# A change to a kernel

A Trainium2 kernel in raw Bass. Each change is traced through the code before it is run; then its result is given, and at the end why.

## The inputs

From the reference program:

~~~python
D_MODEL = 1024
BATCH = 1
SEQ = 256
DEPTH = 2
GRID_W = 64
CTX_LEN = 256
EPS = 1e-6
N_BRANCH = 4
BRANCH_W = 512
POOL_GROUPS = 4
POOL_GC = BRANCH_W // POOL_GROUPS
POOL_WINDOWS = (2, 4, 8, 16)
DIFF_HEADS = 4
DIFF_DH = 64
DIFF_DV = BRANCH_W // DIFF_HEADS
DIFF_QBLOCK = 128
ROPE_BASE = 10000.0
SGU_GROUPS = 4
SGU_GC = BRANCH_W // SGU_GROUPS
SGU_CHUNK = 128
NA_HEADS = 8
NA_DH = BRANCH_W // NA_HEADS
NA_WIN_R = 8
NA_WIN_C = 16
N_EXPERTS = 16
EC_CAPACITY = 2
D_EXPERT = 1024
COL_SIZES = (
    DIFF_HEADS * 2 * DIFF_DH,
    BRANCH_W,
    BRANCH_W,
    BRANCH_W,
    DIFF_HEADS * 2 * DIFF_DH,
    BRANCH_W,
    BRANCH_W,
    BRANCH_W,
    BRANCH_W,
    N_BRANCH * D_MODEL,
)
KV_COLS = sum(COL_SIZES[:4])
IN_COLS = sum(COL_SIZES)
kernel_name = "hybrid_gated_branch_dit_block"
_drawn_inputs = setup_inputs
def setup_inputs(seed: int = 0) -> dict:
    key = jax.random.key(seed)
    ks = jax.random.split(key, 24)
    nrm = lambda k, shape, s: jax.random.normal(k, shape, jnp.float32) * s
    D, L, E, F = D_MODEL, DEPTH, N_EXPERTS, D_EXPERT
    return {
        'x': nrm(ks[0], (BATCH, SEQ, D), 1.0),
        'c': nrm(ks[1], (BATCH, D), 1.0),
        'ctx': nrm(ks[2], (BATCH, CTX_LEN, D), 1.0),
        'c_ctx': nrm(ks[3], (D,), 1.0),
        'w_mod': nrm(ks[4], (L, D, 6 * D), 0.5 * D ** -0.5),
        'b_mod': nrm(ks[5], (L, 6 * D), 0.02),
        'norm1_g': 1.0 + nrm(ks[6], (L, D), 0.02),
        'norm2_g': 1.0 + nrm(ks[7], (L, D), 0.02),
        'w_in': nrm(ks[8], (L, D, IN_COLS), D ** -0.5),
        'pool_w': nrm(ks[9], (L, POOL_GROUPS, POOL_GC, POOL_GC), POOL_GC ** -0.5),
        'pool_scale': 1.0 + nrm(ks[10], (L, BRANCH_W), 0.1),
        'diff_lambda': nrm(ks[11], (L, 4, DIFF_DH), 0.1),
        'diff_subln_g': 1.0 + nrm(ks[12], (L, DIFF_DV), 0.02),
        'sgu_norm_g': 1.0 + nrm(ks[13], (L, BRANCH_W), 0.02),
        'sgu_w': nrm(ks[14], (L, SGU_GROUPS, SGU_CHUNK, SGU_CHUNK), SGU_CHUNK ** -0.5),
        'sgu_b': 1.0 + nrm(ks[15], (L, SGU_GROUPS, SGU_CHUNK), 0.1),
        'na_rpb': nrm(ks[16], (L, NA_HEADS, 2 * NA_WIN_R - 1, 2 * NA_WIN_C - 1), 0.1),
        'w_br': nrm(ks[17], (L, N_BRANCH, BRANCH_W, D), BRANCH_W ** -0.5),
        'w_out': nrm(ks[18], (L, D, D), D ** -0.5),
        'router_w': nrm(ks[19], (L, D, E), D ** -0.5),
        'moe_w1': nrm(ks[20], (L, E, D, F), D ** -0.5),
        'moe_w3': nrm(ks[21], (L, E, D, F), D ** -0.5),
        'moe_w2': nrm(ks[22], (L, E, F, D), F ** -0.5),
        'final_g': 1.0 + nrm(ks[23], (D,), 0.02),
    }
def setup_inputs(seed=0):
    import zlib
    import numpy as np
    out = dict(_drawn_inputs(seed))
    spreads = {}
    factors = {'norm1_g': 5.33,
     'norm2_g': 5.848,
     'diff_lambda': 3.451,
     'diff_subln_g': 8.0,
     'sgu_norm_g': 8.0,
     'sgu_b': 3.22,
     'na_rpb': 8.0,
     'final_g': 2.908}
    for name, (base, spread) in spreads.items():
        noise = np.random.default_rng([zlib.crc32(name.encode()), seed]).standard_normal(out[name].shape)
        drawn = base * np.exp(spread * noise) if base else spread * noise
        out[name] = __import__('jax').numpy.asarray(drawn.astype(out[name].dtype))
    for name, factor in factors.items():
        out[name] = (out[name] * factor).astype(out[name].dtype)
    return out
~~~

## The kernel

This version passes the check below. Parts that the changes do not touch are left out, as marked.

~~~python
import math
from contextlib import ExitStack
import numpy as np
import concourse.bass as bass
from concourse import mybir
D = 1024
T = 256
L = 2
GRID_W = 64
NBR = 4
E = 16
CAP = 2 * T // E
# ... lines 13 to 16 left out
KD = D // 128
MQ = 256
PQ = D // MQ
NEG = -1.0e30
NSLOT = 6
ESLOT = 6
EARLY_SLOTS = 3
EXTRA = (2, 3)
GROUPS = [("su", "f", 3584), ("sv", "t", 4096), ("pz", "f", 3072), ("dk", "f", 0), ("dv", "t", 512),
# ... lines 26 to 30 left out
NW = 4 * len(GROUPS)
NC_ALL = NW + NBR * KD + KD
MERGE_ORDER = (0, 2, 1, 3)
# ... lines 34 to 77 left out
        self.sem, self.per_layer = sem, per_layer
    def at(self, layer, count):
        return self.sem, sum(self.per_layer[:layer]) + count
# ... lines 81 to 127 left out
def tr_units(l):
    blocks = attention_blocks(l)
    nb = len(blocks)
    units = []
    for i in range(attention_slots(l)):
        if i >= 7 and (i - 7) % 4 == 0 and (i - 7) // 4 < nb // 8:
            units.append(dict(kind="o", g=(i - 7) // 4, by="act", slot=i))
        if 0 <= i - 1 < nb:
            units.append(dict(kind="p", b=i - 1, a=0, by="act", slot=i))
            if blocks[i - 1][0] == "na":
                units.append(dict(kind="p", b=i - 1, a=1, by="dve", slot=i))
    for t, u in enumerate(units):
        u["t"] = t
# ... lines 141 to 150 stand in the diff
    steps = []
    for n in range(2 * half):
        u = dict(n=n, p=n // KD, v=n % KD, att=[], mod=[])
# ... lines 154 to 160 stand in the diff
        steps.append(u)
    return steps
def unit_events(u):
    mods = [("mod", m) for m in u["mod"]]
    events = [("gates", 0)] + mods[:-1] + [("gates", 1)] + mods[-1:] + [("proj", None)]
    n, k, order = len(u["att"]), len(events), []
    for i, e in enumerate(events):
        order.append(e)
        order += [("att", u["att"][j]) for j in range(n) if (j + 1) * k // n - 1 == i]
    return order
def paired(v, k):
    return v.rearrange("t (j p r) -> t j r p", p=128, r=4)[:, k // 4, k % 4, :]
def build(nc, A, out):
# ... lines 174 to 179 left out
    with ctx:
        def sb(name, shape, dt=f32, where=ctx):
            return where.enter_context(nc.sbuf_tensor(name, shape, dt))
        def signal(name, *per_layer):
            return Signal(ctx.enter_context(nc.semaphore(name)), list(per_layer))
        def counter(name):
            return ctx.enter_context(nc.semaphore(name))
        ring_par = sb("ring_par", [128, 8192])
        ring = ring_par[:, 0:NSLOT * 1024].rearrange("p (a b) -> p a b", a=NSLOT)
# ... lines 189 to 193 left out
            arena_r = sb("arena_r", [128, 8, 2048], f32r, rounded)
            nab_r = sb("nab_r", [128, 8 * 6 * GRID_W], f32r, rounded)
# ... lines 196 to 221 left out
        PS = ctx.enter_context(nc.psum_tensor("PS", [128, 8, 512], f32))
# ... lines 223 to 227 left out
            return arena[:, i:i + n, :].rearrange("p a b -> p (a b)")
        region = {nm: unit_of(i).rearrange("p (a b) -> p a b", a=4)
                  for nm, i in (("pz", 0), ("dq", 1), ("su", 2), ("nq", 3), ("sv", 3), ("dk", 4), ("nk", 5),
# ... lines 231 to 240 stand in the diff
        htmp = unit_of(6).rearrange("p (a b) -> p a b", a=4)
        g2r = unit_of(7)[:, 0:D]
        xn = work[:, 0:8, :].rearrange("p (m a) b -> p m (a b)", m=4)
# ... lines 244 to 247 left out
        espace = [unit_of(0, 2), unit_of(2, 2), unit_of(4, 2), e_wr[:, :, :].rearrange("p a b -> p (a b)"),
                  e_h[:, 0:2, :].rearrange("p a b -> p (a b)"), e_h[:, 2:4, :].rearrange("p a b -> p (a b)")]
        xspace = [ring_par[:, 0:4096], ring_par[:, 4096:8192], x_work[:, 2 * D:2 * D + 4096]]
# ... lines 251 to 268 left out
        half = small[:, 12:16]
# ... lines 270 to 280 left out
        at = work[:, 4:6, :]
        on = work[:, 6, :]
# ... lines 283 to 286 left out
        loaded = [counter(f"slot_loaded{i}") for i in range(NSLOT)]
        late_loaded = [counter(f"late_loaded{i}") for i in range(KD - NSLOT)]
# ... lines 289 to 295 stand in the diff
        par_loaded = [counter(f"par_loaded{l}") for l in range(L)]
        bias_loaded = counter("bias_loaded")
        gate_bias_loaded = [counter(f"gate_bias_loaded{l}") for l in range(L)]
        bias_masked = signal("bias_masked", 1, 1)
        half_ready = counter("half_ready")
        cond_ready = counter("cond_ready")
        MOD0 = 2
        MODS = [len(mod_steps(l)[0]) + len(mod_steps(l)[1]) + len(late_mod(l)) for l in range(L)]
        MS = [MOD0 + MODS[0], MODS[1]]
        mod_step = signal("mod_step", *[KD * n for n in MS])
# ... lines 306 to 332 left out
        WU = [w_units(l) for l in range(L)]
# ... lines 334 to 336 left out
        w_dve = signal("w_dve", *[n["dve"] for _, n in WU])
# ... lines 338 to 346 left out
        BL = [attention_blocks(l) for l in range(L)]
        NB = [len(b) for b in BL]
        TU = [tr_units(l) for l in range(L)]
        scores = signal("scores", *NB)
# ... lines 351 to 354 left out
        at_act = signal("at_act", *[n["act"] for _, n in TU])
        at_dve = signal("at_dve", *[n["dve"] for _, n in TU])
        pv = signal("pv", *NB)
        NG = [n // 4 for n in NB]
        o_square = signal("o_square", *[n // 2 for n in NG])
        o_ss = signal("o_ss", *[n // 2 for n in NG])
        o_rstd = signal("o_rstd", *[n // 2 for n in NG])
        o_norm = signal("o_norm", *NG)
        NM = NBR * KD
        projs = signal("projs", NM, NM)
        sigs = signal("sigs", NM, NM)
# ... lines 366 to 375 stand in the diff
        mix_sum = signal("mix_sum", *[2 * n for n in NT])
        mix_gated = signal("mix_gated", *[2 * n for n in NT])
# ... lines 378 to 398 left out
        GE = [128 // (CAP * streams(l)) for l in range(L)]
# ... lines 400 to 427 left out
        def e_place(l, n, first):
            if first and ESLOT <= n < ESLOT + EXTRA[l]:
                return n - ESLOT, None, None
            if not first or n >= ESLOT:
                n -= EXTRA[l]
            return None, n % ESLOT, n // ESLOT
        def uses(l, s):
            return len(range(s, 6 * E - EXTRA[l], ESLOT))
        def in_halves(l, s):
            return sum(e_place(l, 5 * GE[l] + g, False)[1] == s for g in range(GE[l]))
        def loaded_before(l, s):
            return sum(uses(m, s) - in_halves(m, s) for m in range(l))
        def freed_before(l, s):
            return sum(uses(m, s) + 1 for m in range(l))
        MERGE = [merge_steps(l) for l in range(L)]
        items, item_at = [], {}
        def item(kind, l, idx, release):
# ... lines 445 to 453 stand in the diff
            for k in range(KD):
                mod_item(0, n, k)
        for l in range(L):
            for q in range(NW + 2):
                item("chunk", l, q, w_lo.at(l, q + 1))
            done = MOD0 if l == 0 else 0
            for u in MERGE[l]:
                for m_, k in u["mod"][:-1]:
                    mod_item(l, done + m_, k)
                item("chunk", l, NW + u["n"] + 2, w_lo.at(l, NW + u["n"] + 3))
# ... lines 464 to 470 stand in the diff
                for k in range(NSLOT):
                    mod_item(l, done + MODS[l] - 1, k)
        def mod_of(l, n):
# ... lines 474 to 477 left out
            first, second = mod_steps(l)
            return (first + second + late_mod(l))[n]
# ... lines 480 to 485 left out
            order = tr_banks(l)
            return [(s, kp, order.index((s, kp))) for kp in range(4) for s in range(2)]
# ... lines 488 to 494 stand in the diff
            return 2 * NT[l] - 4
        def comb_bank(l, j, h):
# ... lines 497 to 506 left out
        def _(sync):
# ... lines 508 to 513 left out
            def load_items(lo, hi):
                for n in range(lo, hi):
                    kind, l, idx, _ = items[n]
                    if n >= NSLOT:
                        sync.wait_ge(*items[n - NSLOT][3])
                    dst = ring[:, n % NSLOT, :]
                    if kind == "mod":
                        ml, part = mod_of(l, idx // KD)
                        src = w_mod_v[ml, :, idx % KD, part * D:(part + 1) * D]
                    elif kind == "br":
                        p, v = idx // KD, idx % KD
                        src = w_br_v[l, MERGE_ORDER[p], :, :, v * 128:(v + 1) * 128]
                        dst = dst[:, 0:512].rearrange("p (k n) -> p k n", k=4)
                    elif idx < NW:
                        _, form, c = GROUPS[idx // 4]
                        ch = idx % 4
                        if form == "f":
                            src = w_in_v[l, :, :, c + ch * 128:c + (ch + 1) * 128]
                            dst = dst.rearrange("p (k n) -> p k n", k=KD)
                        else:
                            src = w_in_v[l, :, 2 * ch:2 * ch + 2, c:c + 512]
                            dst = dst.rearrange("p (k n) -> p k n", k=2)
                    elif idx < NW + NM:
                        n_ = idx - NW
                        c = GATE_COL + MERGE_ORDER[n_ // KD] * D + (n_ % KD) * 128
                        src = w_in_v[l, :, :, c:c + 128]
                        dst = dst.rearrange("p (k n) -> p k n", k=KD)
                    else:
                        src = w_out_v[l, idx - NW - NM]
                    sync.dma_start(dst, src).then_inc(loaded[n % NSLOT], 16)
                    if n in gates_out:
                        store_gates(*gates_out[n])
                    if n in gates_back:
                        spread_gates(*gates_back[n])
            def load_late(l):
                sync.wait_ge(*projs.at(l, NM))
                ml, part = mod_of(l, MS[l] - 1)
                for k in range(NSLOT, KD):
                    sync.dma_start(late_w[:, k - NSLOT, :],
                                   w_mod_v[ml, :, k, part * D:(part + 1) * D]).then_inc(late_loaded[k - NSLOT], 16)
            def store_gates(l, n):
                ml, part = mod_of(l, n)
                sync.wait_ge(*mod_part.at(l, n + 1))
                for s in range(streams(ml)):
                    sync.dma_start(gate_store[ml, part // 3, s, :, :], modp[s::32, n % 2, :]).then_inc(gate_stored.sem, 16)
            def spread_gates(l, n):
                ml, part = mod_of(l, n)
# ... lines 561 to 566 stand in the diff
                    if part == 2:
                        sync.dma_start(g1b[:, s, :], row(s, 128)).then_inc(gate_loaded.sem, 16)
                    else:
                        n_ = 128 // NS
                        sync.dma_start(g2r[s * n_:(s + 1) * n_, :], row(s, n_)).then_inc(gate_loaded.sem, 16)
            gates_out, gates_back = {}, {}
            for n, (kind, l, idx, _) in enumerate(items):
                if kind == "mod" and idx % KD == KD - 1 and mod_of(l, idx // KD)[1] % 3 == 2:
                    end = max(m for m, it in enumerate(items) if it[1] == l)
# ... lines 576 to 586 left out
            for l in range(L):
                end = max(n for n, it in enumerate(items) if it[1] == l) + 1
                late = end - NSLOT * len(late_mod(l))
                load_items(at_item, late)
                at_item = end
                G = GE[l]
# ... lines 593 to 595 left out
                def load_slot(i, n, first):
                    _, s, turn = e_place(l, n, first)
                    sync.wait_ge(e_freed[s], i * G + (freed_before(l, s) + 1 + turn))
                    sync.dma_start(espace[s], rows_of(i, n)).then_inc(e_loaded[s], 16)
                def load_extra(n):
                    e = n - ESLOT
                    if e == 0:
                        for m in range(end - NSLOT, end):
                            sync.wait_ge(*items[m][3])
                    elif e == 1:
                        sync.wait_ge(*shift_logits.at(l, 1))
                    else:
                        sync.wait_ge(*pv.at(l, NB[l]))
                        sync.wait_ge(*m_lo.at(l, KD))
                    sync.dma_start(xspace[e], rows_of(0, n)).then_inc(extra_loaded[e], 16)
                def load_last():
                    for g0 in range(0, G, 2):
                        for hh in range(2):
                            for g in (g0, g0 + 1):
                                n = 5 * G + g
                                _, s, turn = e_place(l, n, False)
                                if hh == 0:
# ... lines 618 to 640 stand in the diff
                    for n in range(6 * G):
                        load_slot(i, n, False)
                for n in range(5 * G):
                    load_slot(NP[l] - 1, n, False)
                load_last()
                sync.wait_ge(extra_used, sum(EXTRA[:l + 1]))
            sync.wait_ge(e_freed[3], freed_before(L, 3))
            sync.dma_start(fin_gain, A["final_g"]).then_inc(consts_loaded, 16)
            out_v = out.rearrange("o (m p) d -> p (o m) d", p=128)
            for m in range(2):
                sync.wait_ge(fin_act, m + 1)
                sync.wait_ge(fin_dve, m + 1)
                sync.dma_start(out_v[:, m, :], fin_out[:, m * D:(m + 1) * D]).then_inc(out_stored, 16)
            sync.wait_ge(out_stored, 32)
        @block.tensor
        def _(pe):
            def mm(o, a, b, first, last):
                return nc.tensor.matmul(o, a, b, start=first, stop=last)
            def take(key):
                slot, use = item_at[key]
                pe.wait_ge(loaded[slot], 16 * (use + 1))
                return ring[:, slot, :]
            def three(o, wh, wl, ah, al, first, last, weights_move):
                if weights_move:
                    mm(o, ah, wh, first, False)
                    mm(o, ah, wl, False, False)
                    return mm(o, al, wh, False, last)
                mm(o, wh, ah, first, False)
                mm(o, wh, al, False, False)
                return mm(o, wl, ah, False, last)
            def mod_post(l, n):
# ... lines 672 to 682 left out
                elif part % 3 == 1 or (l == 0 and n < MOD0):
                    i.then_inc(mod_cols.sem, 1)
            def mod_chunk(l, n, k):
# ... lines 686 to 692 stand in the diff
                        pe.wait_ge(*mod_part.at(l, n))
                    if l == 0 and n == MOD0:
                        pe.wait_ge(*mod_ready.at(0, 1))
# ... lines 696 to 699 left out
                for j in range(PQ):
                    if mod_of(l, n)[1] in (3, 4):
                        dst = o[32 * j:32 * j + 32, :].rearrange("q (p c) -> q p c", c=2)
                        src = by_fours[:, j // 2, j % 2, :, :]
                    else:
                        dst, src = o[32 * j:32 * j + 32, :], w[:, j * MQ:(j + 1) * MQ]
                    i = nc.tensor.matmul(dst, cond[:, k, :], src,
                                         start=(k == 0), stop=(k == KD - 1),
                                         tile_position=(0, 32 * j), skip_group_check=True)
# ... lines 709 to 729 left out
            for l in range(L):
                NS = streams(l)
# ... lines 732 to 736 left out
                def free(bank):
                    if bank in held:
                        o = held[bank]
                        pe.wait_ge(*own(o, w_act, w_dve).at(l, o["nth"]))
# ... lines 741 to 821 left out
                def values(b):
# ... lines 823 to 825 left out
                    if b % 4 == 0 and g >= 1:
                        pe.wait_ge(*o_norm.at(l, g))
                    mine = [u for u in tr if u["kind"] == "p" and u["b"] == b]
                    for u in mine:
                        pe.wait_ge(*own(u, at_act, at_dve).at(l, u["nth"]))
# ... lines 831 to 842 left out
                    i.then_inc(pv.sem, 1)
                def turn_out(u):
                    pe.wait_ge(*o_norm.at(l, u["g"] + 1))
# ... lines 846 to 850 left out
                def attention(slot):
                    if slot == 0:
                        pe.wait_ge(*w_act.at(l, counts["act"]))
                        pe.wait_ge(*w_dve.at(l, counts["dve"]))
# ... lines 855 to 865 left out
                for u in MERGE[l]:
                    n, j, v = u["n"], NW + u["n"], u["v"]
                    for what, arg in unit_events(u):
                        if what == "gates":
# ... lines 870 to 873 left out
                            for k in range(arg * KD // 2, (arg + 1) * KD // 2):
                                i = three(PS[:, 5, 0:tok], wr[:, j % 2, 0, k * 128:(k + 1) * 128],
                                          wr[:, j % 2, 1, k * 128:(k + 1) * 128], hTr[:, 0, k, 0:tok],
                                          hTr[:, 1, k, 0:tok], k == 0, k == KD - 1, False)
                            if arg == 1:
                                i.then_inc(chunk_sum.sem, 1)
                        elif what == "proj":
# ... lines 881 to 897 stand in the diff
                            attention(arg)
                        else:
                            m_, k = arg
# ... lines 901 to 903 left out
                pe.wait_ge(*projs.at(l, NM))
                pe.wait_ge(*pv.at(l, nb))
                for s in range(EARLY_SLOTS):
                    pe.sem_inc(e_freed[s], 1)
                def output(k, m):
                    j = NW + NM + k
                    for n in range(2):
                        if k == 0 and 2 * m + n == 6:
                            pe.wait_ge(*gated.at(l, NM))
# ... lines 913 to 919 left out
                for k in range(KD - 2):
                    pe.wait_ge(*w_lo.at(l, NW + NM + k + 1))
# ... lines 922 to 924 left out
                pe.wait_ge(*w_lo.at(l, NW + NM + KD - 1))
# ... lines 926 to 928 left out
                pe.wait_ge(*w_lo.at(l, NW + NM + KD))
# ... lines 930 to 937 left out
                for s in range(EARLY_SLOTS, ESLOT):
                    pe.sem_inc(e_freed[s], 1)
# ... lines 940 to 1004 left out
                def gather(i):
                    when(sel_ready, NS, NS, i)
                    for h in range(2):
                        for j in range(2):
                            for s in range(NS):
                                m = 2 * s + j
                                ins = nc.tensor.matmul(PS[s * W:(s + 1) * W, 6 + h, :], selp[:, m * W:(m + 1) * W],
                                                       xn[:, at_tile(m), h * 512:(h + 1) * 512], start=(j == 0), stop=(j == 1),
                                                       tile_position=(0, s * W))
                        ins.then_inc(gathered.sem, 1)
                def turn_tokens(i):
                    for bk, copied in enumerate((tok_act, tok_dve)):
                        when(copied, 1, 1, i)
                        for k4 in range(4):
                            ins = nc.tensor.transpose(PS[:, 2 + bk, k4 * 128:(k4 + 1) * 128],
                                                      paired(toks, 4 * bk + k4), ident)
                        ins.then_inc(xs_made.sem, 1)
                def turn_weights(i):
                    when(selg_ready, NS, NS, i)
                    for j in range(2):
                        ins = nc.tensor.transpose(PS[:, 6, j * 128:(j + 1) * 128], selg[:, j, :], ident)
                    ins.then_inc(combT_made.sem, 1)
                def turn_hidden(i):
                    when(hid_ready, 2, 2, i)
                    for bk in range(2):
                        for k4 in range(4):
                            k = 4 * bk + k4
                            ins = nc.tensor.transpose(PS[:, bk, k4 * 128:(k4 + 1) * 128],
                                                      paired(hid, k), ident)
                        ins.then_inc(hidT_made.sem, 1)
                def expert(i, first, last, w, between=None):
                    bank, done_ = ((0, h1_sum), (2, h3_sum), (4, y_sum))[w]
                    src = xsT if w < 2 else hidT
                    n = 2 * G * w
                    for j in range(2):
# ... lines 1040 to 1067 stand in the diff
                    extra, s, _ = e_place(l, n - 1, first)
                    pe.sem_inc(e_freed[s] if extra is None else extra_used, 1)
                def combine(i, j):
                    when(combT_ready, 1, 1, i)
                    for h in range(2):
                        if j == 0:
                            when(y_ready, 2, h + 1, i)
                        elif NS == 2:
# ... lines 1076 to 1108 left out
        def _(act):
# ... lines 1110 to 1113 left out
            def high(l, j):
# ... lines 1115 to 1117 left out
                act.wait_ge(loaded[slot], 16 * (use + 1))
# ... lines 1119 to 1167 left out
            for l in range(L):
                NS = streams(l)
# ... lines 1170 to 1177 left out
                for u in units:
# ... lines 1179 to 1197 left out
                    if u["name"] in ("su", "sv"):
                        nc.scalar.activation(o, bank[:, 0:w], ACT.Gelu_apprx_tanh).then_inc(w_act.sem, 1)
# ... lines 1200 to 1202 left out
                    elif u["name"] == "dq":
                        nc.scalar.activation(o, bank[:, 0:w], ACT.Copy, scale=0.125).then_inc(w_act.sem, 1)
                    else:
                        nc.scalar.activation(o, bank[:, 0:w], ACT.Copy).then_inc(w_act.sem, 1)
                blocks, nb = BL[l], NB[l]
                tr, tr_n = TU[l]
                def attention(i_):
                    for u in tr:
                        if u["slot"] == i_ and u["kind"] == "o":
# ... lines 1212 to 1214 left out
                            nc.scalar.activation(region["dq"][:, :, s * T + qt * 128:s * T + (qt + 1) * 128],
                                                 PS[:, 2 + u["t"] % 2, :].rearrange("p (a b) -> p a b", a=4),
                                                 ACT.Copy, scale=subg).then_inc(at_act.sem, 1)
                    if i_ < nb:
# ... lines 1219 to 1224 left out
                        for a in range(2):
                            ins = nc.scalar.activation(p_t[:, i_ % 2, a, 0:nk], PS[:, a, 0:nk], ACT.Exp,
                                                       bias=nmx[:, i_ % 2, a:a + 1],
                                                       accum_out=rs[:, i_ % 2, a:a + 1])
                        ins.then_inc(exps.sem, 1)
                    for u in tr:
                        if u["slot"] == i_ and u["by"] == "act" and u["kind"] == "p":
# ... lines 1232 to 1235 left out
                            if readers:
                                act.wait_ge(*pv.at(l, readers[-1] + 1))
                            nc.scalar.activation(at[:, u["t"] % 2, 0:nkt * 128], PS[:, 2 + u["t"] % 2, 0:nkt * 128],
                                                 ACT.Copy).then_inc(at_act.sem, 1)
                    g = (i_ - 5) // 4
                    if (i_ - 5) % 4 == 0 and 0 <= g < NG[l] and blocks[4 * g][0] == "diff":
                        act.wait_ge(*pv.at(l, 4 * g + 4))
# ... lines 1243 to 1245 left out
                    elif (i_ - 5) % 4 == 0 and 0 <= g < NG[l]:
                        _, s, qt, _ = blocks[4 * g]
                        act.wait_ge(*pv.at(l, 4 * g + 4))
                        nc.scalar.activation(region["nq"][:, :, s * T + qt * 128:s * T + (qt + 1) * 128],
# ... lines 1250 to 1259 stand in the diff
                    if n >= NM:
# ... lines 1261 to 1276 stand in the diff
                            act.wait_ge(*chunk_sum.at(l, NW + n + 1))
                            if n >= 2:
                                act.wait_ge(*merged.at(l, n - 1))
# ... lines 1280 to 1289 stand in the diff
                    nc.scalar.activation(hTr[:, 0, k, 0:tok], mT[l][:, k, :], ACT.Copy, scale=0.5).then_inc(m_hi.sem, 1)
                if l == 0:
# ... lines 1292 to 1294 left out
                for k in range(2, KD):
                    high(l, NW + NM + k)
                def turned_copy(m):
                    act.wait_ge(*turned_x.at(l, 2 * m + 1))
                    nc.scalar.activation(xT[:, at_tile(m), 0:512], PS[:, 2 * m, :], ACT.Copy).then_inc(turned_act.sem, 1)
# ... lines 1300 to 1309 left out
                nc.scalar.activation(rconst[:, 0:NT[l], :], PS[:, 0, 0:rows].rearrange("p (m e) -> p m e", e=2 * E),
                                     ACT.Copy).then_inc(shift_copied.sem, 1)
# ... lines 1312 to 1323 left out
                def token_copy(i):
                    when(gathered, 2, 1, i)
                    nc.scalar.activation(toks[:, 0:512], PS[:, 6, :], ACT.Copy).then_inc(tok_act.sem, 1)
                def pack(i, last):
# ... lines 1328 to 1338 left out
                    nc.scalar.activation(combT[:, :, :].rearrange("p a b -> p (a b)"), PS[:, 6, 0:256],
                                         ACT.Copy).then_inc(combT_ready.sem, 1)
# ... lines 1341 to 1351 left out
        def _(pool):
# ... lines 1353 to 1378 left out
            for l in range(L):
                NS = streams(l)
# ... lines 1381 to 1436 left out
        def _(dve):
# ... lines 1438 to 1521 left out
            for l in range(L):
                NS = streams(l)
# ... lines 1524 to 1601 left out
                def probabilities(i_):
                    g = (i_ - 6) // 4
                    if (i_ - 6) % 4 == 0 and 0 <= g < NG[l] and blocks[4 * g][0] == "diff":
                        dve.wait_ge(*o_rstd.at(l, g + 1))
                        nc.vector.tensor_tensor(on.rearrange("p (a b) -> p a b", a=4),
                                                PS[:, 4, :].rearrange("p (a b) -> p a b", a=4),
                                                orstd.unsqueeze(2).broadcast_to([128, 4, 128]), ALU.mult)\
                            .then_inc(o_norm.sem, 1)
                    b = i_ - 1
                    if 0 <= b < nb:
# ... lines 1612 to 1623 left out
                        else:
                            r_ = rr[:, b % 2, 0:2]
                            step(nc.vector.reciprocal(r_, rs[:, b % 2, :]))
                            for a in range(2):
                                ins = nc.vector.tensor_scalar(p_t[:, b % 2, a, 0:nk], p_t[:, b % 2, a, 0:nk], r_[:, a:a + 1],
                                                              None, ALU.mult)
                            ins.then_inc(probs.sem, 1)
                def attention(i_):
                    if i_ < nb:
                        kind, s, qt, h = blocks[i_]
                        nk = 2 * T if s == 0 else T
                        dve.wait_ge(*scores.at(l, i_ + 1))
# ... lines 1636 to 1644 left out
                    for u in tr:
# ... lines 1646 to 1649 left out
                        dve.wait_ge(*pv.at(l, u["b"]))
# ... lines 1651 to 1653 left out
                    if (i_ - 5) % 4 == 0 and 0 <= g < NG[l] and blocks[4 * g][0] == "diff":
                        if g >= 1:
                            t_o = [u["t"] for u in tr if u["kind"] == "o" and u["g"] == g - 1][0]
                            dve.wait_ge(*tr_made.at(l, t_o + 1))
                        dve.wait_ge(*o_square.at(l, g + 1))
                        nc.vector.reduce_sum(oss, on.rearrange("p (a b) -> p a b", a=4), axis=AX.X)\
# ... lines 1660 to 1666 stand in the diff
                def projection_low(n):
# ... lines 1668 to 1675 stand in the diff
                    dve.wait_ge(*m_hi.at(l, k + 1))
                    nc.vector.scalar_tensor_tensor(out=hTr[:, 1, k, 0:tok], in0=mT[l][:, k, :], scalar=0.5,
                                                   in1=hTr[:, 0, k, 0:tok].bitcast(f32), op0=ALU.mult,
                                                   op1=ALU.subtract).then_inc(m_lo.sem, 1)
# ... lines 1680 to 1690 stand in the diff
                            attention(arg)
                        elif what == "proj":
                            if n == NM - 1:
# ... lines 1694 to 1696 left out
                            dve.wait_ge(*projs.at(l, n + 1))
                            first = u["p"] == 0
                            dst = mT[l][:, v, :] if first else sgt[:, n % 2, 0:tok]
# ... lines 1700 to 1708 left out
                        elif what == "mod":
                            m_, k = arg
                            if k == 0 and m_ == len(mod_steps(l)[0]):
                                mod_columns(l, l, 1, 3 if l == 0 else 1)
                                if l + 1 < L:
                                    mod_columns(l, l + 1, 0, 3)
# ... lines 1715 to 1724 stand in the diff
                    low(l, NW + NM + k)
                dve.wait_ge(*mod_ready.at(*MODULATED[2 + l]))
                rw = par[:, P_RW:P_RW + KD * E].rearrange("p (k e) -> p k e", k=KD)
                for s in range(NS):
                    ins = nc.vector.tensor_tensor(rwm[:, s, 0:KD * E].rearrange("p (k e) -> p k e", k=KD), rw, modA[:, 1, s, :].unsqueeze(2).broadcast_to([128, KD, E]),
                                                  ALU.mult)
                ins.then_inc(rw_scaled.sem, 1)
# ... lines 1732 to 1773 left out
                ins.then_inc(aff_ready.sem, 1)
                RE = NS * E
# ... lines 1776 to 1928 left out
~~~

## The check

Each version is built for the chip and then run in the instruction-level simulator with its race detector on. The run must end, and the outputs must be finite and agree with the reference within bounds. A version can fail by a data race, a semaphore race, a deadlock, NaN or inf, wrong values, a read of memory that it has not written, or a refusal by the build. The simulator fills memory that was never written with NaN and refuses most reads of bytes that still belong to an earlier tile.

## Change 1, to the kernel above

~~~diff
--- before.py
+++ after.py
@@ -141,10 +141,10 @@
     return by_engine(units)
 def mod_steps(l):
     first = [(l, 3), (l, 4)] + ([(l + 1, 0), (l + 1, 1)] if l + 1 < L else [])
-    second = [(l, 2)] if l == 0 else [(l, 2), (l, 5)]
+    second = [(l, 2)]
     return first, second
 def late_mod(l):
-    return [(l, 5)] if l == 0 else []
+    return [(l, 5)]
 def merge_steps(l):
     first, second = mod_steps(l)
     half, slots = NBR * KD // 2, attention_slots(l)
@@ -154,7 +154,7 @@
         if n < half:
             u["att"] = list(range(n * slots // half, (n + 1) * slots // half))
         todo, start, at_ = (first, 0, n) if n < half else (second, len(first), n - half)
-        spread = half if n < half else half * len(second) // 2
+        spread = half if n < half else half // 2
         u["mod"] = [(start + t // KD, t % KD)
                     for t in range(at_ * KD * len(todo) // spread, (at_ + 1) * KD * len(todo) // spread)
                     if t < KD * len(todo)]
@@ -231,10 +231,11 @@
                                 ("dv", 6), ("nv", 7))}
         branches = unit_of(0, 4).rearrange("p (i k t) -> p i k t", i=NBR, k=4)
         nab = nab_all[:, :].rearrange("p (h n) -> p h n", h=8)
-        split_hi = {1: 4, 3: 5}
+        split_hi = {2: 4, 1: 5, 3: 4}
         br_hi_of = {i: arena_r[:, u, :].rearrange("p (k t) -> p k t", k=4) for i, u in split_hi.items()}
         br_lo_of = {i: arena_r[:, i, :].rearrange("p (k t) -> p k t", k=4) for i in split_hi}
-        wbr = nab_r[:, 0:2048].rearrange("p (a b c) -> p a b c", a=2, b=2)
+        wbr_early = arena_r[:, 6, :].rearrange("p (a b c) -> p a b c", a=2, b=2)
+        wbr_late = nab_r[:, 0:2048].rearrange("p (a b c) -> p a b c", a=2, b=2)
         x_flat = x[:, :, :].rearrange("p a b -> p (a b)")
         mT = [x_flat[:, :].rearrange("p (k t) -> p k t", k=KD), x_flat[:, 2 * D:].rearrange("p (k t) -> p k t", k=KD)]
         g1b = unit_of(6).rearrange("p (a b) -> p a b", a=2)
@@ -289,7 +290,7 @@
         e_loaded = [counter(f"expert_loaded{i}") for i in range(ESLOT)]
         e_freed = [counter(f"expert_freed{i}") for i in range(ESLOT)]
         extra_loaded = [counter(f"extra_loaded{i}") for i in range(max(EXTRA))]
-        last_loaded = [counter(f"last_loaded{i}") for i in range(2)]
+        last_loaded = [counter(f"last_loaded{i}") for i in range(4)]
         extra_used = counter("extra_used")
         consts_loaded = counter("consts_loaded")
         x_loaded = counter("x_loaded")
@@ -366,10 +367,11 @@
         gated = signal("gated", NM, NM)
         merged = signal("merged", NM, NM)
         HALF = NM // 2
-        branch_hi = signal("branch_hi", 8, 8)
-        branch_lo = signal("branch_lo", 8, 8)
-        wbr_hi = signal("wbr_hi", NM - HALF, NM - HALF)
-        wbr_lo = signal("wbr_lo", NM - HALF, NM - HALF)
+        SPLIT = KD
+        branch_hi = signal("branch_hi", 12, 12)
+        branch_lo = signal("branch_lo", 12, 12)
+        wbr_hi = signal("wbr_hi", NM - SPLIT, NM - SPLIT)
+        wbr_lo = signal("wbr_lo", NM - SPLIT, NM - SPLIT)
         m_hi = signal("m_hi", KD, KD)
         m_lo = signal("m_lo", KD, KD)
         x_back = counter("x_back")
@@ -445,9 +447,11 @@
             item_at[kind, l, idx] = (len(items) % NSLOT, len(items) // NSLOT)
             items.append((kind, l, idx, release))
         def branch_items(n):
-            if n < HALF - 1:
+            if n < SPLIT - 1:
                 return [n]
-            return [n, n + 1] if n == HALF - 1 else [m for m in (n + 1,) if m < NM]
+            return [n, n + 1] if n == SPLIT - 1 else [m for m in (n + 1,) if m < NM]
+        def wbr(n):
+            return (wbr_early if n < HALF else wbr_late)[:, n % 2, :, :]
         def mod_item(l, n, k):
             item("mod", l, KD * n + k, mod_step.at(l, KD * n + k + 1))
         for n in range(MOD0):
@@ -464,7 +468,7 @@
                 for m_, k in u["mod"][-1:]:
                     mod_item(l, done + m_, k)
                 for n in branch_items(u["n"]):
-                    item("br", l, n, projs.at(l, n + 1) if n < HALF else wbr_lo.at(l, n - HALF + 1))
+                    item("br", l, n, projs.at(l, n + 1) if n < SPLIT else wbr_lo.at(l, n - SPLIT + 1))
             for k in range(2, KD):
                 item("chunk", l, NW + NM + k, w_lo.at(l, NW + NM + k + 1))
             for n in range(len(late_mod(l))):
@@ -488,7 +492,7 @@
         def mod_bank(l, n):
             if l == 0 and n < MOD0:
                 return 6
-            return 5 if l == 0 and n == MS[0] - 1 else 7
+            return 5 if n == MS[l] - 1 else 7
         def logits_bank(l):
             return 2 if NT[l] == 4 else 4
         def pool_adds(l):
@@ -561,6 +565,7 @@
                 NS = streams(ml)
                 sync.wait_ge(*gate_stored.at(l, 16 * NS * (1 + part // 3)))
                 sync.wait_ge(*pv.at(l, NB[l]))
+                sync.wait_ge(*projs.at(l, HALF))
                 def row(s, copies):
                     return gate_store[ml, part // 3, s, :, :].rearrange("j n -> (j n)").partition_broadcast(copies)
                 for s in range(NS):
@@ -618,23 +623,19 @@
                                     sync.wait_ge(e_freed[s], (NP[l] - 1) * G + (freed_before(l, s) + 1 + turn))
                                 cols_ = slice(hh * 2048, (hh + 1) * 2048)
                                 sync.dma_start(espace[s][:, cols_], rows_of(NP[l] - 1, n)[:, cols_])\
-                                    .then_inc(last_loaded[hh], 16)
+                                    .then_inc(last_loaded[g0 + hh], 16)
                 for n in range(EARLY_SLOTS):
                     load_slot(0, n, True)
-                if late < end:
-                    load_items(late, end)
-                    load_late(l)
-                else:
+                if EXTRA[l] > 2:
                     load_extra(ESLOT + 2)
-                    load_extra(ESLOT)
+                load_items(late, end)
+                load_late(l)
                 for n in range(EARLY_SLOTS, ESLOT):
                     load_slot(0, n, True)
-                if late < end:
-                    load_extra(ESLOT)
+                load_extra(ESLOT)
                 load_extra(ESLOT + 1)
-                if late < end:
-                    store_gates(l, MS[l] - 1)
-                    spread_gates(l, MS[l] - 1)
+                store_gates(l, MS[l] - 1)
+                spread_gates(l, MS[l] - 1)
                 for n in range(ESLOT + EXTRA[l], 6 * G):
                     load_slot(0, n, True)
                 with sync.Fori(1, NP[l] - 1) as i:
@@ -686,7 +687,7 @@
                 if ("mod", l, KD * n + k) in item_at:
                     w = take(("mod", l, KD * n + k))
                 else:
-                    pe.wait_ge(late_loaded[k - NSLOT], 16)
+                    pe.wait_ge(late_loaded[k - NSLOT], 16 * (l + 1))
                     w = late_w[:, k - NSLOT, :]
                 if k == 0:
                     if n:
@@ -881,17 +882,17 @@
                             if n:
                                 pe.wait_ge(*gated.at(l, n))
                             b = MERGE_ORDER[u["p"]]
-                            if n < HALF:
+                            if n < SPLIT:
                                 br = take(("br", l, n))
                             else:
-                                pe.wait_ge(*wbr_lo.at(l, n - HALF + 1))
-                                pe.wait_ge(*branch_lo.at(l, 4 * (u["p"] - 1)))
+                                pe.wait_ge(*wbr_lo.at(l, n - SPLIT + 1))
+                                pe.wait_ge(*branch_lo.at(l, 4 * u["p"]))
                             for k in range(4):
                                 c = slice(k * 128, (k + 1) * 128)
-                                if n < HALF:
+                                if n < SPLIT:
                                     i = mm(PS[:, 6, 0:tok], br[:, c], branches[:, b, k, 0:tok], k == 0, k == 3)
                                 else:
-                                    i = three(PS[:, 6, 0:tok], wbr[:, n % 2, 0, c], wbr[:, n % 2, 1, c],
+                                    i = three(PS[:, 6, 0:tok], wbr(n)[:, 0, c], wbr(n)[:, 1, c],
                                               br_hi_of[b][:, k, 0:tok], br_lo_of[b][:, k, 0:tok], k == 0, k == 3, False)
                             i.then_inc(projs.sem, 1)
                         elif what == "att":
@@ -1040,28 +1041,29 @@
                         if j == 1 and between is not None:
                             between()
                         halves = last and w == 2 and j == 1
-                        for g in range(G):
-                            extra, s, turn_ = e_place(l, n + g, first)
-                            if extra is not None:
-                                pe.wait_ge(extra_loaded[extra], 16 * (1 if extra >= EXTRA[0] else l + 1))
-                            elif not halves:
-                                pe.wait_ge(e_loaded[s], i * (16 * G) + 16 * (loaded_before(l, s) + turn_ + 1))
-                        for kk in range(4):
-                            k = 4 * j + kk
-                            if halves and kk % 2 == 0:
-                                pe.wait_ge(last_loaded[kk // 2], 16 * sum(GE[:l + 1]))
-                            for h in range(2):
-                                for g in range(G):
-                                    extra, s, _ = e_place(l, n + g, first)
-                                    space = espace[s] if extra is None else xspace[extra]
-                                    for st in range(NS):
-                                        r = st * W + g * CAP
-                                        ins = nc.tensor.matmul(
-                                            PS[r:r + CAP, bank + h, :], src[:, k, r:r + CAP],
-                                            space[:, kk * D + h * 512:kk * D + (h + 1) * 512],
-                                            start=(k == 0), stop=(k == KD - 1), tile_position=(0, r))
-                                    if kk == 3 and h == 1 and not (j == 1 and g == G - 1):
-                                        ins.then_inc(e_freed[s] if extra is None else extra_used, 1)
+                        for two in range(0, G, 2):
+                            for g in (two, two + 1):
+                                extra, s, turn_ = e_place(l, n + g, first)
+                                if extra is not None:
+                                    pe.wait_ge(extra_loaded[extra], 16 * (1 if extra >= EXTRA[0] else l + 1))
+                                elif not halves:
+                                    pe.wait_ge(e_loaded[s], i * (16 * G) + 16 * (loaded_before(l, s) + turn_ + 1))
+                            for kk in range(4):
+                                k = 4 * j + kk
+                                if halves and kk % 2 == 0:
+                                    pe.wait_ge(last_loaded[two + kk // 2], 32 * sum(G_ > two for G_ in GE[:l + 1]))
+                                for h in range(2):
+                                    for g in (two, two + 1):
+                                        extra, s, _ = e_place(l, n + g, first)
+                                        space = espace[s] if extra is None else xspace[extra]
+                                        for st in range(NS):
+                                            r = st * W + g * CAP
+                                            ins = nc.tensor.matmul(
+                                                PS[r:r + CAP, bank + h, :], src[:, k, r:r + CAP],
+                                                space[:, kk * D + h * 512:kk * D + (h + 1) * 512],
+                                                start=(k == 0), stop=(k == KD - 1), tile_position=(0, r))
+                                        if kk == 3 and h == 1 and not (j == 1 and g == G - 1):
+                                            ins.then_inc(e_freed[s] if extra is None else extra_used, 1)
                         n += G
                     ins.then_inc(done_.sem, 1)
                     when(done_, 1, 1, i)
@@ -1250,10 +1252,16 @@
                                              PS[:, 4, :].rearrange("p (a b) -> p a b", a=4)[:, :, ::-1], ACT.Copy)\
                             .then_inc(o_norm.sem, 1)
                 def branch_high(t):
-                    b, k = MERGE_ORDER[2 + t // 4], t % 4
-                    act.wait_ge(*pv.at(l, nb))
-                    act.wait_ge(*at_act.at(l, tr_n["act"]))
-                    act.wait_ge(*o_norm.at(l, NG[l]))
+                    b, k = MERGE_ORDER[1 + t // 4], t % 4
+                    if t < 4:
+                        act.wait_ge(*w_dve.at(l, counts["dve"]))
+                        act.wait_ge(*scores.at(l, nb // 2))
+                    else:
+                        act.wait_ge(*pv.at(l, nb))
+                        act.wait_ge(*at_act.at(l, tr_n["act"]))
+                        act.wait_ge(*o_norm.at(l, NG[l]))
+                        if t >= 8:
+                            act.wait_ge(*projs.at(l, HALF))
                     nc.scalar.activation(br_hi_of[b][:, k, 0:tok], branches[:, b, k, 0:tok], ACT.Copy)\
                         .then_inc(branch_hi.sem, 1)
                 def projection_high(n):
@@ -1261,16 +1269,18 @@
                         return
                     slot, use = item_at["br", l, n]
                     act.wait_ge(loaded[slot], 16 * (use + 1))
-                    if n >= HALF + 2:
+                    if n >= SPLIT + 2:
                         act.wait_ge(*projs.at(l, n - 1))
-                    nc.scalar.activation(wbr[:, n % 2, 0, :], ring[:, slot, 0:512], ACT.Copy).then_inc(wbr_hi.sem, 1)
+                    act.wait_ge(*pv.at(l, nb // 2 if n < HALF else nb))
+                    nc.scalar.activation(wbr(n)[:, 0, :], ring[:, slot, 0:512], ACT.Copy).then_inc(wbr_hi.sem, 1)
                 for u in MERGE[l]:
                     n = u["n"]
                     if n == HALF:
-                        for t in range(4):
+                        for t in range(4, 8):
                             branch_high(t)
-                        projection_high(HALF)
-                    for what, arg in unit_events(u):
+                    for e, (what, arg) in enumerate(unit_events(u)):
+                        if n == SPLIT - 1 and e < 4:
+                            branch_high(e)
                         if what == "att":
                             attention(arg)
                         elif what == "gates" and arg == 1:
@@ -1280,10 +1290,10 @@
                             nc.scalar.activation(sgt[:, n % 2, 0:tok], PS[:, 5, 0:tok], ACT.Tanh, scale=0.5)\
                                 .then_inc(sigs.sem, 1)
                             high(l, NW + n + 2)
-                    if n >= HALF:
+                    if n >= SPLIT - 1:
                         projection_high(n + 1)
                     if HALF <= n < HALF + 4:
-                        branch_high(4 + n - HALF)
+                        branch_high(8 + n - HALF)
                 for k in range(KD):
                     act.wait_ge(*merged.at(l, NM - KD + k + 1))
                     act.wait_ge(*chunk_sum.at(l, NW + NM))
@@ -1660,7 +1670,7 @@
                             .then_inc(o_ss.sem, 1)
                 done = MOD0 if l == 0 else 0
                 def branch_low(t):
-                    b, k = MERGE_ORDER[2 + t // 4], t % 4
+                    b, k = MERGE_ORDER[1 + t // 4], t % 4
                     dve.wait_ge(*branch_hi.at(l, t + 1))
                     nc.vector.tensor_tensor(br_lo_of[b][:, k, 0:tok], branches[:, b, k, 0:tok],
                                             br_hi_of[b][:, k, 0:tok].bitcast(f32), ALU.subtract).then_inc(branch_lo.sem, 1)
@@ -1668,8 +1678,8 @@
                     if n >= NM:
                         return
                     slot, _ = item_at["br", l, n]
-                    dve.wait_ge(*wbr_hi.at(l, n - HALF + 1))
-                    nc.vector.tensor_tensor(wbr[:, n % 2, 1, :], ring[:, slot, 0:512], wbr[:, n % 2, 0, :].bitcast(f32),
+                    dve.wait_ge(*wbr_hi.at(l, n - SPLIT + 1))
+                    nc.vector.tensor_tensor(wbr(n)[:, 1, :], ring[:, slot, 0:512], wbr(n)[:, 0, :].bitcast(f32),
                                             ALU.subtract).then_inc(wbr_lo.sem, 1)
                 EARLY = 4
                 def merged_low(k):
@@ -1680,11 +1690,12 @@
                 for u in MERGE[l]:
                     n, v = u["n"], u["v"]
                     if n == HALF:
-                        for t in range(4):
+                        for t in range(4, 8):
                             branch_low(t)
-                        projection_low(HALF)
                     events = unit_events(u)
-                    for (what, arg), after in zip(events, events[1:] + [(None, None)]):
+                    for e, ((what, arg), after) in enumerate(zip(events, events[1:] + [(None, None)])):
+                        if n == SPLIT - 1 and e < 4:
+                            branch_low(e)
                         if after[0] == "att":
                             probabilities(after[1])
                         if what == "att":
@@ -1715,10 +1726,10 @@
                             if k == KD - 1:
                                 mod_out(l, done + m_)
                     low(l, NW + n + 2)
-                    if n >= HALF:
+                    if n >= SPLIT - 1:
                         projection_low(n + 1)
                     if HALF <= n < HALF + 4:
-                        branch_low(4 + n - HALF)
+                        branch_low(8 + n - HALF)
                 for k in range(EARLY, KD):
                     merged_low(k)
                 for k in range(2, KD):
~~~

### Trace

1. The hunks, in order.
- `mod_steps`/`late_mod`: part 5 of layer 1 moves from `second` to the late group. `merge_steps`: `spread` becomes 8 in the second half.
- `split_hi` gains branch 2 (hi in arena unit 4), and branch 3 moves from unit 5 to 4. `wbr` becomes `wbr_early` (unit 6) and `wbr_late` (`nab_r`).
- `last_loaded` grows to 4. SPLIT = 8; `branch_hi`/`branch_lo` count 12, `wbr_hi`/`wbr_lo` count 24.
- `branch_items` and the releases of `br` items pivot on SPLIT. `mod_bank` gives bank 5 to the late part of both layers.
- `spread_gates` adds a wait on `projs` 16. `load_last` signals `last_loaded[g0 + hh]`. The order of late loads changes.
- PE: the `late_loaded` wait scales with the layer, `proj` splits from n = 8, and the experts loop in pairs.
- ACT and DVE: `branch_high`/`branch_low` and `projection_high`/`projection_low` start at step 7.

2. Modulation counts. Layer 0: first 4, second 1, late 1, so MODS 6 and MS 8. Layer 1: 2 + 1 + 1 = 4, so MS 4. Late items use `done + MODS[l] - 1`: 7 and 3, which equal `MS[l] - 1`. With `spread` 8 and one second part, steps 16 to 23 take one chunk each. Layer 0's first half takes 4·8/16 = 2 per step, layer 1's takes 1. The late part has chunks 0..5 in the ring and 6, 7 in `late_w`; `late_loaded` reaches 16, then 32, matching `16 * (l + 1)`. Closed.

3. Does the late gate get stored twice? `gates_out` needs `idx % KD == KD - 1`, and late ring items stop at k = 5, so only the explicit `store_gates(l, MS[l] - 1)` stores it. Closed.

4. Unit 4 holds `dk`. Branch 2's high part writes it after `scores.at(l, nb // 2)`. The `o` units number nb//8 groups of four, from g = 0, so the first half of the blocks is diff and the last `dk` reader is inside that count. The low part overwrites unit 2 in place after `branch_hi`; `proj` 8 reads both after `branch_lo` 4·p = 4. Closed.

5. Branch 3's high part reuses unit 4. Its readers are projections 8..15 of branch 2. t = 8..11 waits on `projs.at(l, HALF)`, which is 16. Branch 1 takes unit 5 (`nk`) after `pv` nb. PE waits 8 for p = 2 and 12 for p = 3. ACT issues t = 4..7 at n = 16 and t = 8..11 at the ends of steps 16..19, before p = 3 begins at 24. Closed.

6. `wbr_early` in unit 6 replaces `dv`. Its reads end at `pv` nb/2, which `projection_high` waits for. Parity buffer n%2 was last read by projection n − 2, and the wait is `projs` n − 1. n = 8 and 9 have no predecessor, and n = 16 moves to `nab_r` under `pv` nb. For n = 17 the last reader of the odd buffer is early-only. n = 18 waits on 17, covering n = 16. `g1b` overwrites unit 6 only after `projs` 16. Closed.

7. Can the ring stall around the pivot? Layer 0 near step 7 holds m, chunk, m, br7, br8, then m, chunk, m, br9. br9 waits br7's release (`projs` 8, with br7 still direct). The mod after br9 waits br8's release (`wbr_lo` 1). DVE produces that at the end of step 7, from ACT at the same place, and needs no later item. Closed for the ring.

8. Can ACT wait on a score that needs ACT's own next exp? At step 7, e = 0, `branch_high(0)` waits `scores` nb/2. Scores use banks 0 and 1 only, since exp reads `PS[:, a, 0:nk]`. Block nb/2 − 1 therefore needs the exp of block nb/2 − 2 first. With nb = 32, ACT must have passed slot 14 before step 7. Step 7 starts at slot 7·slots//16. With 34 slots this is 14, and ACT would block before exp 14 while PE needs it. With 35 or 36 it is 15, and scores of block 15 can go. For nb = 16, 18 slots give 7 and 20 give 8, both sufficient.

9. `attention_slots` is left out. The printed consumers require at least nb + 2: ACT's last copy is at slot nb + 1. The guards `0 <= g < NG[l]` and the `o` spacing of 7 + 4g, carried over all NG groups, would fit nb + 4. The printed lines do not decide it, so this remains the main exposure.

10. `pv` nb/2 at the end of step 7: ACT's wait at slot 5 + 4g for `pv` 4g + 4 suggests that values of block b run by slot b + 2. That puts `pv` nb/2 at slot nb/2 + 1. With nb + 4 slots, step 7 ends after slot nb/2 + 1 in both layers (17 and 9), so it is met. With fewer slots the wait crosses into step 8, and its safety depends on PE's left-out order of values and transposes.

11. Experts: GE = [2, 4]. `last_loaded[0..1]` receive 32 per layer, and `32 * sum(G_ > two ...)` gives 32, 64. Indices 2, 3 are used in layer 1 only: 32. Rows r = g·32 occupy separate 32-partition quadrants. The Trainium skill's PSUM page makes zero regions per bank and quadrant, so the next pair starting between one pair's k 0..3 and its k 4..7 does not clear that pair's bits. The freed increments keep one per (j, g), the last being the `sem_inc` after. The pair order also matches `load_last`'s g0 order. Closed.

12. Late order in layer 1: `load_extra(ESLOT + 2)` waits `pv` and `m_lo` KD. All merge and output chunks are already issued, and none of those signals needs a late item. `load_extra(ESLOT)` waits for the last six items' releases, which are now late `mod_step`s already loaded. No cycle is seen. Whether `late_w` overlaps `xspace[2]` is in left-out lines, as is the layer 1 use of bank 5 beside `output`; neither is guessed at.

13. `spread_gates` for part 2 waits `projs` 16. Its mod items belong to steps 16..23, after br15 in the ring, so the sync queue has already issued what projection 15 needs. Closed.

14. Weighing: buffer reuse and semaphore counts close throughout. The riskiest access is the `wbr_early` and unit 4 write during attention, closed by `act.wait_ge(*pv.at(l, nb // 2 if n < HALF else nb))` and the `scores` wait. The one possible fault is a deadlock in layer 0 at step 7, if the slot count is the minimum nb + 2. The choice of both half-way waits fits a larger count. The forecast leans to a pass, with deadlock as the alternative.

Verdict before the run: it passes the check (chance of passing: 60 in 100).

### Result

The version passed the check. It also gave the right result on a Trainium2 chip.

## Why change 1 passed

A near version failed with a semaphore race:

~~~text
SemaphoreRace: PE (I-9118) waits for semaphore $123 last_loaded0 >= 64, which can be met by SP (I-1048) (incremented it to 48), SP (I-1050) (incremented it to 64) and also by SP (I-1054) (incremented it to 80), SP (I-1056) (incremented it to 96): on hardware the wait may pass after either.
~~~

From that version to this one:

~~~diff
--- before.py
+++ after.py
@@ -291,5 +291,5 @@
         e_freed = [counter(f"expert_freed{i}") for i in range(ESLOT)]
         extra_loaded = [counter(f"extra_loaded{i}") for i in range(max(EXTRA))]
-        last_loaded = [counter(f"last_loaded{i}") for i in range(2)]
+        last_loaded = [counter(f"last_loaded{i}") for i in range(4)]
         extra_used = counter("extra_used")
         consts_loaded = counter("consts_loaded")
@@ -624,5 +624,5 @@
                                 cols_ = slice(hh * 2048, (hh + 1) * 2048)
                                 sync.dma_start(espace[s][:, cols_], rows_of(NP[l] - 1, n)[:, cols_])\
-                                    .then_inc(last_loaded[hh], 16)
+                                    .then_inc(last_loaded[g0 + hh], 16)
                 for n in range(EARLY_SLOTS):
                     load_slot(0, n, True)
@@ -1052,5 +1052,5 @@
                                 k = 4 * j + kk
                                 if halves and kk % 2 == 0:
-                                    pe.wait_ge(last_loaded[kk // 2], 16 * (sum(GE[:l]) + two + 2))
+                                    pe.wait_ge(last_loaded[two + kk // 2], 32 * sum(G_ > two for G_ in GE[:l + 1]))
                                 for h in range(2):
                                     for g in (two, two + 1):
~~~

The place most easily broken is the last expert load of layer 1. `GE` is [2, 4], so `load_last` issues two pairs of tiles, each in two column halves, and PE now consumes a pair at a time.

The near version gave both pairs the same counter, `last_loaded[hh]`. Layer 0 left `last_loaded0` at 32. Layer 1's first pair raises it to 48 and 64, and the second pair's first halves to 80 and 96. PE's first wait was 16·(2+0+2) = 64. The message says exactly this: 64 can be met by I-1048 and I-1050, and also by I-1054 and I-1056. The Trainium skill's DMA page gives the rule: a DMA raises its semaphore by single steps from engines that finish independently, so a later DMA in flight can fill an earlier one's count. PE could then read columns that had not landed.

Here `.then_inc(last_loaded[g0 + hh], 16)` gives each pair and half its own counter. Counters 0 and 1 total 32 after layer 0 and 64 after layer 1; counters 2 and 3 total 32. The wait `32 * sum(G_ > two for G_ in GE[:l + 1])` asks for 32 in layer 0, then 64 and 32. Each equals everything issued on that counter up to the end of its layer, and layer 1's increments come after `e_freed` waits that PE meets only after layer 0's waits, so nothing later can fill it.

The trace in hindsight. The forecast was right. Step 11 decided it by recounting 32, 64 and 32, but did not ask whether another pair's increments could meet a wait, the near version's fault.

Step 7 is false: "br9 waits br7's release". With six slots br9 waits the second mod item of step 7. "The mod after br9 waits br8's release" is false too: it waits br7's, and the next chunk waits br8's. Step 11's "Rows r = g·32" omits `st * W`.

Steps 8 to 10 rested on the left-out `attention_slots` and on a guess about when values run; the pass shows no deadlock at step 7, not the slot count. Step 12 left the overlap of `late_w` and bank 5 open; the race detector reported nothing there.

To carry over. When a consumer is changed to wait for part of a batch of DMAs, check that every increment a threshold does not count is ordered after the wait or after the increments it counts; if later transfers of the batch on the same counter are ordered after neither, give each part its own.
